# A change to a kernel

A Trainium2 kernel in Tile. Each change is traced through the code before it is run; then its result is given, and at the end why.

## The inputs

From the reference program:

~~~python
D_MODEL = 1024
BATCH = 1
SEQ = 1024
DEPTH = 2
N_MIXERS = 2
CONV_WIDTH = 3
HEAD_DIM = 64
N_Q_HEADS = D_MODEL // HEAD_DIM
N_KV_HEADS = 4
GROUP = N_Q_HEADS // N_KV_HEADS
WINDOW = 128
BLOCK = 128
D_FF = ((8 * D_MODEL // 3 + 255) // 256) * 256
QKV_WIDTH = (N_Q_HEADS + 2 * N_KV_HEADS) * HEAD_DIM
N_CONV_LAYERS = (DEPTH + 1) // 2
N_ATTN_LAYERS = DEPTH // 2
EPS = 1e-6
kernel_name = "hybrid_shortconv_swa_sink_alibi_swiglu"
_drawn_inputs = setup_inputs
def setup_inputs(seed: int = 0) -> dict:
    key = jax.random.key(seed)
    ks = jax.random.split(key, 14)
    f32 = jnp.float32
    d = D_MODEL
    def w(k, shape, fan_in):
        return jax.random.normal(k, shape, f32) * (fan_in ** -0.5)
    return {
        "x": jax.random.normal(ks[0], (BATCH, SEQ, d), f32),
        "conv_w_in": w(ks[1], (N_CONV_LAYERS, d, 3 * d), d),
        "conv_w": w(ks[2], (N_CONV_LAYERS, CONV_WIDTH, d), CONV_WIDTH),
        "conv_w_out": w(ks[3], (N_CONV_LAYERS, d, d), d),
        "attn_w_qkv": w(ks[4], (N_ATTN_LAYERS, d, QKV_WIDTH), d),
        "attn_q_gain": 1.0 + 0.05 * jax.random.normal(ks[5], (N_ATTN_LAYERS, HEAD_DIM), f32),
        "attn_k_gain": 1.0 + 0.05 * jax.random.normal(ks[6], (N_ATTN_LAYERS, HEAD_DIM), f32),
        "attn_sinks": 0.5 * jax.random.normal(ks[7], (N_ATTN_LAYERS, N_Q_HEADS), f32),
        "attn_w_o": w(ks[8], (N_ATTN_LAYERS, N_Q_HEADS * HEAD_DIM, d), N_Q_HEADS * HEAD_DIM),
        "norm_mixer": 1.0 + 0.05 * jax.random.normal(ks[9], (DEPTH, d), f32),
        "norm_ffn": 1.0 + 0.05 * jax.random.normal(ks[10], (DEPTH, d), f32),
        "ffn_w_gate_up": w(ks[11], (DEPTH, d, 2 * D_FF), d),
        "ffn_w_down": w(ks[12], (DEPTH, D_FF, d), D_FF),
    }
def setup_inputs(seed=0):
    import zlib
    import numpy as np
    out = dict(_drawn_inputs(seed))
    spreads = {}
    factors = {'attn_q_gain': 6.288, 'attn_k_gain': 6.275, 'attn_sinks': 200.0}
    for name, (base, spread) in spreads.items():
        noise = np.random.default_rng([zlib.crc32(name.encode()), seed]).standard_normal(out[name].shape)
        drawn = base * np.exp(spread * noise) if base else spread * noise
        out[name] = __import__('jax').numpy.asarray(drawn.astype(out[name].dtype))
    for name, factor in factors.items():
        out[name] = (out[name] * factor).astype(out[name].dtype)
    return out
~~~

## The kernel

This version passes the check below.

~~~python
from contextlib import ExitStack
import concourse.bass as bass
import concourse.tile as tile
from concourse import mybir
from concourse._compat import with_exitstack
F32 = mybir.dt.float32
F32R = mybir.dt.float32r
AF = mybir.ActivationFunctionType
ALU = mybir.AluOpType
P = 128
D = 1024
T = 1024
NK = D // P
NB = T // P
HD = 64
NH = 16
DFF = 2816
NF = DFF // P
NCONV = 3
EPS = 1e-6
MASKED = -1e30
PAIRS = [(i, 4 + i) for i in range(4)] + [(8 + i, 12 + i) for i in range(4)]
HEADS = [h for pair in PAIRS for h in pair]
SLOPES = [2.0 ** (-8.0 * (h + 1) / NH) for h in HEADS]
C_GAIN = 0
C_CONV = C_GAIN + 4 * NK
C_SINK = C_CONV + NCONV * NK
C_QG = C_SINK + NH
C_KG = C_QG + 1
C_INVS = C_KG + 1
C_NEGS = C_INVS + NH
C_ONES = C_NEGS + NH
C_HALF = C_ONES + 1
C_ID = C_HALF + 2
C_DIST = C_ID + P
C_END = C_DIST + 2 * P
LAG = 7
FFN_CHUNKS = [3, 3, 3, 3, 2, 2, 3, 3]
@with_exitstack
def trunk_kernel(ctx: ExitStack, tc: tile.TileContext, xT, small, w_in, w_out, w_qk, w_v, w_o, w_gu, w_dn, out):
    nc = tc.nc
    sb = ctx.enter_context(tc.tile_pool(name="sb", bufs=1))
    pm = ctx.enter_context(tc.tile_pool(name="pm", bufs=1, space=bass.MemoryType.PSUM))
    dve, act, pool, pe = nc.vector, nc.scalar, nc.gpsimd, nc.tensor
    uid = [0]
    def slot(tag, shape=(P, D), dtype=F32, bufs=1):
        uid[0] += 1
        return sb.tile(list(shape), dtype, tag=tag, name=f"{tag}_{uid[0]}", bufs=bufs)
    def pair_slot(tag):
        return slot(tag, (P, 2, D), F32R)
    def bank(tag):
        uid[0] += 1
        return pm.tile([P, 512], F32, tag=tag, name=f"{tag}_{uid[0]}", bufs=4 if tag == "acc" else 1)
    def plain(ap):
        return ap.bitcast(F32)
    class Weights:
        def __init__(self):
            self.raw = slot("WR", bufs=2)
            self.hi = self.lo = None
        def alloc(self):
            self.hi = slot("WH", dtype=F32R, bufs=2)
            self.lo = slot("WL", dtype=F32R, bufs=2)
        def load(self, src, k0, n):
            c = slice(k0 * P, (k0 + n) * P)
            nc.sync.dma_start(self.raw[:, c].rearrange("p (k c) -> p k c", c=P), src)
        def split(self, k0, n, hi_eng, lo_eng):
            c = slice(k0 * P, (k0 + n) * P)
            if self.hi is None:
                self.alloc()
            if hi_eng is act:
                act.copy(self.hi[:, c], self.raw[:, c])
            else:
                hi_eng.tensor_copy(self.hi[:, c], self.raw[:, c])
            lo_eng.tensor_tensor(self.lo[:, c], self.raw[:, c], plain(self.hi)[:, c], ALU.subtract)
    def load_w(src, n, hi_eng=act, lo_eng=dve):
        w = Weights()
        w.load(src, 0, n)
        w.split(0, n, hi_eng, lo_eng)
        return w
    SPARE = ("P0", "P1")
    class Acc:
        def __init__(self, tags=("acc", "acc")):
            self.parts = [(bank(tags[h]), slice(h * 512, h * 512 + 512)) for h in (0, 1)]
        def half(self, h):
            return self.parts[h][0]
    def product_step(ps, w, xs, k, first, last):
        wh = w.hi[:, k * P : (k + 1) * P]
        wl = w.lo[:, k * P : (k + 1) * P]
        for j in (0, 1):
            for h in (0, 1):
                c = slice(h * 512, h * 512 + 512)
                pe.matmul(ps.half(h), wh, xs[:, j, c], start=first and j == 0, stop=False)
            yield
        for h in (0, 1):
            c = slice(h * 512, h * 512 + 512)
            pe.matmul(ps.half(h), wl, xs[:, 0, c], start=False, stop=last)
        yield
    def product(ps, w, operands, n=None):
        n = n or len(operands)
        for k in range(n):
            yield from product_step(ps, w, operands[k], k, k == 0, k == n - 1)
    def run(gen):
        for _ in gen:
            pass
    def times(out_t, ps, in1):
        for src, c in ps.parts:
            dve.tensor_tensor(out_t[:, c], src, in1[:, c], ALU.mult)
    cst = slot("cst", (P, C_END))
    nc.scalar.dma_start(cst[:, :C_SINK], small[:, :C_SINK])
    X = [slot(f"X{k}") for k in range(NK)]
    ident = cst[:, C_ID : C_ID + P]
    ones = cst[:, C_ONES : C_ONES + 1]
    half = cst[:, C_HALF : C_HALF + 2]
    dist = cst[:, C_DIST : C_DIST + 2 * P]
    state = {}
    def finish_x(stage, m, first, hi_eng=act, ss_eng=pool):
        g = cst[:, C_GAIN + stage * NK + m : C_GAIN + stage * NK + m + 1]
        if first:
            state["xs"] = {}
        xs = pair_slot(f"XS{m}")
        state["xs"][m] = xs
        if hi_eng is act:
            act.activation(xs[:, 0, :], X[m], AF.Copy, scale=g)
        else:
            hi_eng.tensor_scalar(xs[:, 0, :], X[m], g, None, ALU.mult)
        dve.scalar_tensor_tensor(xs[:, 1, :], X[m], g, plain(xs[:, 0, :]), ALU.mult, ALU.subtract)
        if first:
            state["ss"] = slot("G1")
            act.activation(state["ss"], X[m], AF.Square)
        else:
            sq = slot("G2")
            act.activation(sq, X[m], AF.Square)
            ss_eng.tensor_tensor(state["ss"], state["ss"], sq, ALU.add)
    def rsqrt(y, m, shape):
        t = slot("rs_t", shape, bufs=2)
        act.activation(t, m, AF.Ln)
        act.activation(y, t, AF.Exp, scale=-0.5)
        dve.tensor_tensor(t, y, y, ALU.mult)
        dve.tensor_tensor(t, t, m, ALU.mult)
        dve.tensor_scalar(t, t, -0.5, 1.5, ALU.mult, ALU.add)
        dve.tensor_tensor(y, y, t, ALU.mult)
    def token_r():
        ss = state["ss"]
        ps = bank("P2")
        for b in range(NB):
            pe.matmul(ps[:, b : b + 1], ss[:, b * P : (b + 1) * P], ones, start=True, stop=True)
        m = slot("rs_m", (P, NB))
        dve.tensor_scalar(m, ps[:, 0:NB], 1.0 / D, EPS, ALU.mult, ALU.add)
        r = slot("r", (P, NB))
        rsqrt(r, m, (P, NB))
        state["mean"] = m
        return r
    def token_r_rows():
        ss = state["ss"]
        one = slot("s0", (P, P), F32R)
        dve.memset(plain(one), 1.0)
        hi, lo = slot("G3", dtype=F32R), slot("G4", dtype=F32R)
        m, t, rb = slot("G2"), slot("G5"), slot("G0")
        for h in range(2):
            c = slice(h * 512, h * 512 + 512)
            act.copy(hi[:, c], ss[:, c])
            dve.tensor_tensor(lo[:, c], ss[:, c], plain(hi)[:, c], ALU.subtract)
            ps = bank(("P2", "P3")[h])
            pe.matmul(ps, one, hi[:, c], start=True, stop=False)
            pe.matmul(ps, one, lo[:, c], start=False, stop=True)
            dve.tensor_scalar(m[:, c], ps, 1.0 / D, EPS, ALU.mult, ALU.add)
            act.activation(t[:, c], m[:, c], AF.Ln)
            act.activation(rb[:, c], t[:, c], AF.Exp, scale=-0.5)
            dve.tensor_tensor(t[:, c], rb[:, c], rb[:, c], ALU.mult)
            dve.scalar_tensor_tensor(t[:, c], t[:, c], -0.5, m[:, c], ALU.mult, ALU.mult)
            dve.scalar_tensor_tensor(rb[:, c], t[:, c], 1.5, rb[:, c], ALU.add, ALU.mult)
        return rb
    def add_x(m, ps, store=False):
        for src, c in ps.parts:
            dve.tensor_tensor(X[m][:, c], src, X[m][:, c], ALU.add)
            if store:
                nc.sync.dma_start(out[m * P : (m + 1) * P, c], X[m][:, c])
    def residual_tile(src, operands, m, stage=None, first=False, store=False):
        w = load_w(src, len(operands))
        ps = Acc()
        yield from product(ps, w, operands)
        add_x(m, ps, store)
        if stage is not None:
            finish_x(stage, m, first)
    def conv_layer():
        groups = [[0, 1], [2, 3, 4], [5, 6, 7]]
        z = {}
        def w_out_part(g, m):
            js = groups[g]
            last = g == 2
            run(
                residual_tile(
                    w_out[m][:, js[0] : js[-1] + 1, :],
                    [z[j] for j in js],
                    m,
                    stage=1 if last else None,
                    first=m == 0,
                )
            )
        def in_tile(m, tags=("acc", "acc")):
            ps = Acc(tags)
            run(product(ps, load_w(w_in[m], NK), xs))
            return ps
        ps_b, ps_x = Acc(), Acc()
        wb, wx = Weights(), Weights()
        for k in range(NK):
            if k % 2 == 0:
                wb.load(w_in[0][:, k : k + 2, :], k, 2)
                wb.split(k, 2, act, pool)
            nc.sync.dma_start(X[k], xT[k * P : (k + 1) * P, :])
            if k % 2 == 0:
                wx.load(w_in[2 * NK][:, k : k + 2, :], k, 2)
                wx.split(k, 2, act, pool)
            if k == 1:
                nc.scalar.dma_start(cst[:, C_SINK:], small[:, C_SINK:])
            finish_x(0, k, k == 0, hi_eng=dve, ss_eng=dve if k % 2 else pool)
            run(product_step(ps_b, wb, state["xs"][k], k, k == 0, k == NK - 1))
            run(product_step(ps_x, wx, state["xs"][k], k, k == 0, k == NK - 1))
        xs = [state["xs"][k] for k in range(NK)]
        rb = token_r_rows()
        ps_c = in_tile(NK, SPARE)
        for j in range(NK):
            if j > 0:
                ps_b = in_tile(j)
            t1 = slot(f"G{3 + j % 2}")
            times(t1, ps_b, rb)
            if j == 2:
                for m in range(NK):
                    w_out_part(0, m)
            if j == 5:
                for m in range(4):
                    w_out_part(1, m)
            if j > 0:
                ps_x = in_tile(2 * NK + j)
            u = slot(f"G{5 + j % 2}")
            times(u, ps_x, rb)
            dve.tensor_tensor(u, u, t1, ALU.mult)
            y = slot(f"G{7 + j % 2}")
            cw = [cst[:, C_CONV + w * NK + j : C_CONV + w * NK + j + 1] for w in range(NCONV)]
            act.activation(y, u, AF.Copy, scale=cw[2])
            for s in (1, 2):
                dve.scalar_tensor_tensor(
                    y[:, s:T], u[:, 0 : T - s], cw[2 - s], y[:, s:T], ALU.mult, ALU.add
                )
            dve.tensor_tensor(y, y, rb, ALU.mult)
            if j > 0:
                ps_c = in_tile(NK + j)
            times(y, ps_c, y)
            z[j] = pair_slot(f"A{j % 6}")
            act.copy(z[j][:, 0, :], y)
            dve.tensor_tensor(z[j][:, 1, :], y, plain(z[j][:, 0, :]), ALU.subtract)
        for m in range(4, NK):
            w_out_part(1, m)
        for m in range(NK):
            w_out_part(2, m)
    def ffn_layer(layer, next_stage):
        xs = [state["xs"][k] for k in range(NK)]
        chunks = []
        f = 0
        for n in FFN_CHUNKS:
            chunks.append(list(range(f, f + n)))
            f += n
        assert f == NF
        acts = {}
        last_chunk = len(chunks) - 1
        def down(c, m):
            fs = chunks[c]
            last = c == last_chunk
            run(
                residual_tile(
                    w_dn[layer, m][:, fs[0] : fs[-1] + 1, :],
                    [acts[f] for f in fs],
                    m,
                    stage=next_stage if last else None,
                    first=m == 0,
                    store=last and next_stage is None,
                )
            )
        def gate_up(m, tags=("acc", "acc")):
            ps = Acc(tags)
            run(product(ps, load_w(w_gu[layer, m], NK), xs))
            return ps
        gates = {0: gate_up(0)}
        ups = {0: Acc()}
        for n, _ in enumerate(product(ups[0], load_w(w_gu[layer, NF], NK), xs)):
            if n == 3 * NK // 2:
                rb = token_r_rows()
        gates[1] = gate_up(1, SPARE)
        for c, fs in enumerate(chunks):
            for n, f in enumerate(fs):
                if f not in gates:
                    gates[f] = gate_up(f)
                g = slot(f"G{3 + f % 2}")
                times(g, gates.pop(f), rb)
                state["silu"] = act.activation(g, g, AF.Silu)
                if f not in ups:
                    ups[f] = gate_up(NF + f)
                u = slot(f"G{5 + f % 2}")
                times(u, ups.pop(f), rb)
                dve.tensor_tensor(u, u, g, ALU.mult)
                acts[f] = pair_slot(f"A{f % 6}")
                act.copy(acts[f][:, 0, :], u)
                dve.tensor_tensor(acts[f][:, 1, :], u, plain(acts[f][:, 0, :]), ALU.subtract)
                if c > 0:
                    if c < last_chunk:
                        if n == 0:
                            for m in range(NK):
                                down(c - 1, m)
                    else:
                        lo = n * NK // len(fs)
                        hi = (n + 1) * NK // len(fs)
                        for m in range(lo, hi):
                            down(c - 1, m)
        for m in range(NK):
            down(last_chunk, m)
    def attention_layer():
        xs = [state["xs"][k] for k in range(NK)]
        sinks = slot("sinks", (P, NH))
        dve.tensor_tensor(sinks, cst[:, C_SINK : C_SINK + NH], cst[:, C_INVS : C_INVS + NH], ALU.mult)
        qkg = slot("qkg", (P, 1))
        dve.scalar_tensor_tensor(
            qkg, cst[:, C_QG : C_QG + 1], 1.0 / HD**0.5, cst[:, C_KG : C_KG + 1], ALU.mult, ALU.mult
        )
        def head_stats(sq):
            st = bank("acc")
            for b in range(NB):
                pe.matmul(st[:, 2 * b : 2 * b + 2], sq[:, b * P : (b + 1) * P], half, start=True, stop=True)
            return st
        def head_mean(st):
            m = slot("hr_m", (P, NB, 2), bufs=2)
            dve.scalar_tensor_tensor(
                m,
                st[:, 0 : 2 * NB].rearrange("p (b h) -> p b h", h=2),
                1.0 / HD,
                eps_r.unsqueeze(2).to_broadcast([P, NB, 2]),
                ALU.mult,
                ALU.add,
            )
            return m
        def head_log(m):
            y = slot("hr_y", (P, NB, 2), bufs=3)
            act.activation(y, m, AF.Ln)
            return y
        def head_guess(y, inv):
            act.activation(y, y, AF.Exp, scale=-0.5)
            t = slot("hr_t", (P, NB, 2), bufs=2)
            dve.tensor_tensor(t, y, y, ALU.mult)
            if inv is not None:
                dve.tensor_tensor(y, y, inv.unsqueeze(1).to_broadcast([P, NB, 2]), ALU.mult)
            return t
        def head_newton(y, t, m):
            dve.scalar_tensor_tensor(t, t, -0.5, m, ALU.mult, ALU.mult)
            dve.scalar_tensor_tensor(y, t, 1.5, y, ALU.add, ALU.mult)
        def head_r(m):
            y = head_log(m)
            head_newton(y, head_guess(y, None), m)
            return y
        vh = slot("A4", (P, NB, 256), F32R)
        vl = slot("A5", (P, NB, 256), F32R)
        def project_v(q):
            ps = []
            for i in range(4):
                if i % 2 == 0:
                    pb = bank("acc")
                ps.append(pb[:, (i % 2) * 256 : (i % 2) * 256 + 256])
                t = slice((4 * q + i) * P, (4 * q + i + 1) * P)
                for k in range(NK):
                    wh, wl = wv[k // 4]
                    c = slice((k % 4) * 256, (k % 4) * 256 + 256)
                    pe.matmul(ps[i], xs[k][:, 0, t], wh[:, c], start=k == 0, stop=False)
                    pe.matmul(ps[i], xs[k][:, 0, t], wl[:, c], start=False, stop=False)
                    pe.matmul(ps[i], xs[k][:, 1, t], wh[:, c], start=False, stop=k == NK - 1)
            return ps
        def keep_v(q, ps):
            for i in range(4):
                b = 4 * q + i
                act.activation(vh[:, b, :], ps[i], AF.Copy, scale=r[:, b : b + 1])
                dve.scalar_tensor_tensor(
                    vl[:, b, :], ps[i], r[:, b : b + 1], plain(vh[:, b, :]), ALU.mult, ALU.subtract
                )
        kz = {}
        def project_k(g):
            ps = Acc()
            run(product(ps, load_w(w_qk[NK + g], NK), xs))
            raw = slot(f"G{3 + g}")
            sq = slot(f"G{g}")
            for src, c in ps.parts:
                act.activation(raw[:, c], src, AF.Copy, scale=qkg)
                act.activation(sq[:, c], src, AF.Square)
            return raw, sq
        def keep_k(g, raw, y):
            wide = slot(f"G{5 + g}", (P, NB, 2, HD))
            dve.tensor_copy(wide, y.unsqueeze(3).to_broadcast([P, NB, 2, HD]))
            wide = wide.rearrange("p b h d -> p b (h d)")
            for q in range(2):
                pb = bank(("P0", "P1")[q])
                for b in range(4):
                    pe.matmul(pb[:, b * P : (b + 1) * P], wide[:, 4 * q + b, :], ident, start=True, stop=True)
                c = slice(q * 512, q * 512 + 512)
                dve.tensor_tensor(raw[:, c], raw[:, c], pb, ALU.mult)
            hi, lo = pair_slot(f"A{2 * g}"), pair_slot(f"A{2 * g + 1}")
            for e in range(2):
                rows = slice(e * HD, (e + 1) * HD)
                rest = slice((1 - e) * HD, (2 - e) * HD)
                act.copy(hi[rows, e, :], raw[rows, :])
                dve.tensor_copy(hi[rest, e, :], raw[rows, :])
                dve.tensor_tensor(lo[rows, e, :], raw[rows, :], plain(hi[rows, e, :]), ALU.subtract)
                dve.tensor_tensor(lo[rest, e, :], raw[rows, :], plain(hi[rows, e, :]), ALU.subtract)
            kz[g] = (hi, lo)
        Q = {}
        O = {}
        S = {}
        PT = {}
        def keep_q(i, acc):
            t = {}
            def part(h):
                if h == 0:
                    t["q"] = [slot(f"G{3 + i % 2}", dtype=F32R), slot(f"G{5 + i % 2}", dtype=F32R)]
                src, c = acc.parts[h]
                for e, q in enumerate(t["q"]):
                    rows = slice(e * HD, (e + 1) * HD)
                    rest = slice((1 - e) * HD, (2 - e) * HD)
                    act.copy(q[rows, c], src[rows, :])
                    dve.tensor_tensor(q[rest, c], src[rows, :], plain(q)[rows, c], ALU.subtract)
            def squares():
                t["sq"] = slot("G7")
                for src, c in acc.parts:
                    act.activation(t["sq"][:, c], src, AF.Square)
            def stats():
                t["st"] = head_stats(t["sq"])
            def mean():
                t["m"] = head_mean(t["st"])
                t["y"] = head_log(t["m"])
            def guess():
                t["t"] = head_guess(t["y"], cst[:, C_INVS + 2 * i : C_INVS + 2 * i + 2])
            def newton():
                head_newton(t["y"], t["t"], t["m"])
                Q[i] = (t["q"], t["y"])
            return [lambda: part(0), lambda: part(1), squares, stats, mean, guess, newton]
        def key_blocks(b):
            return [1] if b == 0 else [0, 1]
        def scores(i, b):
            hi, lo = kz[i // 4]
            k0 = max(b - 1, 0)
            n = (b + 1 - k0) * P
            t = slice(b * P, (b + 1) * P)
            kc = slice(k0 * P, (k0 + 2) * P)
            ps = bank("P0").rearrange("p (e c) -> p e c", e=2)
            for e, q in enumerate(Q[i][0]):
                pe.matmul(ps[:, e, :], q[:, t], hi[:, e, kc], start=True, stop=False)
                pe.matmul(ps[:, e, :], q[:, t], lo[:, e, kc], start=False, stop=True)
            S[i, b] = {"ps": ps, "n": n}
        def scores_out(i, b):
            u = S[i, b]
            s = u["s"] = slot(("s0", "s1", "G2")[(i * NB + b) % 3], (P, 2, 2 * P))
            if b == 0:
                dve.memset(s[:, :, 0:P], MASKED)
            lo = 2 * P - u["n"]
            skip = 1 if lo == 0 else 0
            for e in range(2):
                act.activation(
                    s[:, e, lo + skip :], u["ps"][:, e, skip : u["n"]], AF.Copy, scale=Q[i][1][:, b, e : e + 1]
                )
            dve.tensor_copy(s[:, :, 0], sinks[:, 2 * i : 2 * i + 2])
        def maxima(i, b):
            u = S[i, b]
            mx = u["mx"] = slot("mx", (P, 2), bufs=3)
            for e in range(2):
                se = u["s"][:, e, :]
                dve.tensor_tensor_reduce(se, se, dist, 1.0, -3e38, ALU.add, ALU.max, mx[:, e : e + 1])
            dve.tensor_tensor(mx, mx, cst[:, C_NEGS + 2 * i : C_NEGS + 2 * i + 2], ALU.mult)
        def exponents(i, b):
            u = S[i, b]
            den = u["den"] = slot("den", (P, 2), bufs=3)
            for e in range(2):
                se = u["s"][:, e, :]
                act.activation(
                    se, se, AF.Exp, bias=u["mx"][:, e : e + 1], scale=SLOPES[2 * i + e], accum_out=den[:, e : e + 1]
                )
        def divide(i, b):
            u = S[i, b]
            dve.reciprocal(u["den"], u["den"])
            if b > 0:
                pool.memset(u["s"][:, :, 0], 0.0)
            for e in range(2):
                se = u["s"][:, e, P if b == 0 else 1 :]
                dve.tensor_scalar(se, se, u["den"][:, e : e + 1], None, ALU.mult)
        def turn(i, b):
            s = S.pop((i, b))["s"]
            ps = bank("P1" if b % 2 else "P3").rearrange("p (k e c) -> p k e c", k=2, e=2)
            for kb in key_blocks(b):
                for e in range(2):
                    pe.transpose(ps[:, kb, e, :], s[:, e, kb * P : (kb + 1) * P], ident)
            PT[i, b] = ps
        def turn_hi(i, b):
            ps = PT[i, b]
            both = slot(f"G{b % 2}", (P, 2, 2, 2, P), F32R)
            f = key_blocks(b)[0]
            act.copy(both[:, 0, f:], ps[:, f:])
            PT[i, b] = (ps, both)
        def turn_lo(i, b):
            ps, both = PT[i, b]
            f = key_blocks(b)[0]
            dve.tensor_tensor(both[:, 1, f:], ps[:, f:], plain(both[:, 0, f:]), ALU.subtract)
        def values(i, b):
            both = PT.pop((i, b))[1]
            th, tl = both[:, 0], both[:, 1]
            kbs = key_blocks(b)
            g = slice((i // 4) * P, (i // 4) * P + P)
            ps = bank("P2")[:, 0 : 2 * P].rearrange("p (e c) -> p e c", e=2)
            for n, kb in enumerate(kbs):
                blk = b - 1 + kb
                first, last = n == 0, n == len(kbs) - 1
                pe.matmul(ps, vh[:, blk, g], th[:, kb], start=first, stop=False)
                pe.matmul(ps, vh[:, blk, g], tl[:, kb], start=False, stop=False)
                pe.matmul(ps, vl[:, blk, g], th[:, kb], start=False, stop=last)
            if b == 0:
                if i < 4:
                    O[i] = slot(f"G{8 + i}")
                elif i == 4:
                    both = slot("A1", (P, 2, D))
                    O[4], O[5] = both[:, 0, :], both[:, 1, :]
                elif i == 6:
                    O[6] = slot("G8")
                elif i == 7:
                    O[7] = slot("XS7", (P, 2, D))[:, 0, :]
            t = slice(b * P, (b + 1) * P)
            act.copy(O[i][0:HD, t], ps[0:HD, 0, :])
            dve.tensor_copy(O[i][HD:P, t], ps[HD:P, 1, :])
        units = [(i, b) for i in range(NK) for b in range(NB)]
        NU = len(units)
        pos = {"n": -LAG, "rate": 1}
        later = []
        def more(work):
            for _ in range(1):
                next(work, None)
        def step(work):
            n = pos["n"]
            pos["n"] += 1
            at = lambda d, f: f(*units[n - d]) if 0 <= n - d < NU else None
            at(0, scores)
            more(work)
            at(0, scores_out)
            at(2, turn)
            at(0, maxima)
            more(work)
            at(1, exponents)
            at(1, divide)
            at(2, turn_hi)
            at(2, turn_lo)
            at(3, values)
            more(work)
            for _ in range(pos["rate"]):
                if later:
                    later.pop(0)()
        o_split = {}
        def split_o(i, tag):
            o_split[i] = pair_slot(tag)
            act.copy(o_split[i][:, 0, :], O[i])
            pool.tensor_tensor(o_split[i][:, 1, :], O[i], plain(o_split[i][:, 0, :]), ALU.subtract)
        table = act.preload_act_table_set("natural_log_exp_and_others")
        tc.add_manual_dep(
            table.ins,
            state["silu"].ins.name,
            mybir.DependencyInfo(mybir.DependencyClass.NoSync, mybir.DependencyReason.DATA),
            reason="the set that serves the layer is loaded once, after the last Silu",
        )
        k0 = project_k(0)
        wv = []
        for q in range(2):
            raw = slot("WR", bufs=2)
            nc.sync.dma_start(raw.rearrange("p (k c) -> p k c", c=256), w_v[:, 4 * q : 4 * q + 4, :])
            hi = slot(f"G{8 + q}", dtype=F32R)
            lo = slot(f"G{10 + q}", dtype=F32R)
            dve.tensor_copy(hi, raw)
            dve.tensor_tensor(lo, raw, plain(hi), ALU.subtract)
            wv.append((hi, lo))
        r = token_r()
        eps_r = slot("eps_r", (P, NB))
        dve.tensor_scalar(eps_r, state["mean"], EPS, None, ALU.mult)
        k1 = project_k(1)
        m0 = head_mean(head_stats(k0[1]))
        y0 = head_r(m0)
        v_ps = project_v(0)
        keep_v(0, v_ps)
        keep_k(0, k0[0], y0)
        m1 = head_mean(head_stats(k1[1]))
        y1 = head_r(m1)
        v_ps = project_v(1)
        keep_v(1, v_ps)
        keep_k(1, k1[0], y1)
        w = load_w(w_qk[0], NK, dve, pool)
        acc = Acc()
        run(product(acc, w, xs))
        early = [0, 1, 2, 3, 4]
        late = [5, 6, 7]
        E = mybir.EngineType
        with tc.manual_schedule(engines={E.PE, E.Activation, E.DVE, E.Pool}):
            later += keep_q(0, acc)
            w = load_w(w_qk[1], NK, dve, pool)
            w_next = None
            for i in range(1, NK):
                acc = Acc()
                work = product(acc, w, xs)
                for k in range(NK):
                    if k == 0:
                        w_next = Weights()
                        if i + 1 < NK:
                            n_next = NK
                            w_next.load(w_qk[i + 1], 0, NK)
                        else:
                            n_next = len(early)
                            w_next.load(w_o[0][:, 0:n_next, :], 0, n_next)
                    if i == 6 and k == 0:
                        split_o(0, "A0")
                    step(work)
                    if i == NK - 1 and k in (1, 3, 5, 7):
                        split_o((k + 1) // 2, f"XS{(k - 1) // 2}")
                    if k in (3, 4, 5, 6) and 2 * (k - 3) < n_next:
                        w_next.split(2 * (k - 3), min(2, n_next - 2 * (k - 3)), dve, pool)
                run(work)
                later += keep_q(i, acc)
                w = w_next
            for m in range(NK):
                acc = Acc()
                work = product(acc, w, o_split, len(early))
                for k in range(len(early)):
                    if m + 1 < NK and k == 0:
                        w_next = Weights()
                        w_next.load(w_o[m + 1][:, 0 : len(early), :], 0, len(early))
                    step(work)
                    if m + 1 < NK and k in (1, 2, 3):
                        w_next.split(2 * (k - 1), 1 if k == 3 else 2, dve, pool)
                run(work)
                later.append(lambda m=m, acc=acc: add_x(m, acc))
                w = w_next
            while later:
                later.pop(0)()
            assert pos["n"] >= NU + 3
        for i in late:
            split_o(i, f"A{i - 3}")
        for m in range(NK):
            run(residual_tile(w_o[m][:, len(early) :, :], [o_split[i] for i in late], m, stage=3, first=m == 0))
    conv_layer()
    ffn_layer(0, 2)
    attention_layer()
    ffn_layer(1, None)
def _tiles(w):
    import numpy as np
    k, m = w.shape[0] // P, w.shape[1] // P
    return np.ascontiguousarray(w.reshape(k, P, m, P).transpose(2, 1, 0, 3))
def _small(inp):
    import numpy as np
    f = np.float32
    def cols(v):
        return v.reshape(-1, P).T
    c = np.zeros((P, C_END), f)
    gains = [inp["norm_mixer"][0], inp["norm_ffn"][0], inp["norm_mixer"][1], inp["norm_ffn"][1]]
    for s, g in enumerate(gains):
        c[:, C_GAIN + s * NK : C_GAIN + (s + 1) * NK] = cols(g)
    for w in range(NCONV):
        c[:, C_CONV + w * NK : C_CONV + (w + 1) * NK] = cols(inp["conv_w"][0, w])
    c[:, C_SINK : C_SINK + NH] = inp["attn_sinks"][0][HEADS][None, :]
    c[:, C_QG] = np.concatenate([inp["attn_q_gain"][0]] * 2)
    c[:, C_KG] = np.concatenate([inp["attn_k_gain"][0]] * 2)
    slopes = np.array(SLOPES, np.float64)
    c[:, C_INVS : C_INVS + NH] = (1.0 / slopes).astype(f)[None, :]
    c[:, C_NEGS : C_NEGS + NH] = (-slopes).astype(f)[None, :]
    c[:, C_ONES] = 1.0
    c[:HD, C_HALF] = 1.0
    c[HD:, C_HALF + 1] = 1.0
    c[:, C_ID : C_ID + P] = np.eye(P, dtype=f)
    d = np.arange(P)[:, None] + P - np.arange(2 * P)[None, :]
    c[:, C_DIST : C_DIST + 2 * P] = np.where((d >= 0) & (d < P), -d.astype(f), f(MASKED))
    c[:, C_DIST] = 0.0
    return c
def _layout(inp):
    import numpy as np
    qkv = inp["attn_w_qkv"][0]
    head_cols = np.concatenate([np.arange(h * HD, (h + 1) * HD) for h in HEADS])
    qk = np.concatenate([qkv[:, : NH * HD][:, head_cols], qkv[:, NH * HD : NH * HD + 256]], axis=1)
    wv = qkv[:, NH * HD + 256 :]
    return {
        "xT": np.ascontiguousarray(inp["x"][0].T),
        "small": _small(inp),
        "w_in": _tiles(inp["conv_w_in"][0]),
        "w_out": _tiles(inp["conv_w_out"][0]),
        "w_qk": _tiles(qk),
        "w_v": np.ascontiguousarray(wv.reshape(NK, P, 256).transpose(1, 0, 2)),
        "w_o": _tiles(inp["attn_w_o"][0][head_cols, :]),
        "w_gu": np.stack([_tiles(w) for w in inp["ffn_w_gate_up"]]),
        "w_dn": np.stack([_tiles(w) for w in inp["ffn_w_down"]]),
    }
_NAMES = ["xT", "small", "w_in", "w_out", "w_qk", "w_v", "w_o", "w_gu", "w_dn"]
def kernel(**inputs):
    import numpy as np
    import concourse.bacc as bacc
    from concourse.bass_utils import run_bass_kernel_spmd
    arrays = _layout({k: np.asarray(v) for k, v in inputs.items()})
    nc = bacc.Bacc("TRN2", target_bir_lowering=False, num_devices=1, dynamic_dma_scratch_size=1024)
    args = [
        nc.dram_tensor(f"in_{n}", arrays[n].shape, mybir.dt.from_np(arrays[n].dtype), kind="ExternalInput").ap()
        for n in _NAMES
    ]
    args.append(nc.dram_tensor("out_0", (D, T), F32, kind="ExternalOutput").ap())
    with tile.TileContext(nc) as tc:
        trunk_kernel(tc, *args)
    r = run_bass_kernel_spmd(nc, [{f"in_{n}": arrays[n] for n in _NAMES}], core_ids=[0])
    return np.ascontiguousarray(r.results[0]["out_0"].T)[None]
~~~

## The check

Each version is built for the chip and then run in the instruction-level simulator with its race detector on. The run must end, and the outputs must be finite and agree with the reference within bounds. A version can fail by a data race, a semaphore race, a deadlock, NaN or inf, wrong values, a read of memory that it has not written, or a refusal by the build. The simulator fills memory that was never written with NaN and refuses most reads of bytes that still belong to an earlier tile. Tile gives a tile its slot at its first write; tiles of one tag take their slots in the order in which the code first writes them, while other ready work may be reordered; a deadlock over slots is found when the kernel is built.

## Change 1, to the kernel above

~~~diff
--- before.py
+++ after.py
@@ -34,7 +34,7 @@
 C_ID = C_HALF + 2
 C_DIST = C_ID + P
 C_END = C_DIST + 2 * P
-LAG = 7
+LAG = 8
 FFN_CHUNKS = [3, 3, 3, 3, 2, 2, 3, 3]
 @with_exitstack
 def trunk_kernel(ctx: ExitStack, tc: tile.TileContext, xT, small, w_in, w_out, w_qk, w_v, w_o, w_gu, w_dn, out):
@@ -321,8 +321,8 @@
         dve.scalar_tensor_tensor(
             qkg, cst[:, C_QG : C_QG + 1], 1.0 / HD**0.5, cst[:, C_KG : C_KG + 1], ALU.mult, ALU.mult
         )
-        def head_stats(sq):
-            st = bank("acc")
+        def head_stats(sq, st=None):
+            st = st or bank("acc")
             for b in range(NB):
                 pe.matmul(st[:, 2 * b : 2 * b + 2], sq[:, b * P : (b + 1) * P], half, start=True, stop=True)
             return st
@@ -413,30 +413,40 @@
         PT = {}
         def keep_q(i, acc):
             t = {}
-            def part(h):
-                if h == 0:
+            def part(h, e):
+                if h == 0 and e == 0:
                     t["q"] = [slot(f"G{3 + i % 2}", dtype=F32R), slot(f"G{5 + i % 2}", dtype=F32R)]
                 src, c = acc.parts[h]
-                for e, q in enumerate(t["q"]):
-                    rows = slice(e * HD, (e + 1) * HD)
-                    rest = slice((1 - e) * HD, (2 - e) * HD)
-                    act.copy(q[rows, c], src[rows, :])
-                    dve.tensor_tensor(q[rest, c], src[rows, :], plain(q)[rows, c], ALU.subtract)
-            def squares():
-                t["sq"] = slot("G7")
-                for src, c in acc.parts:
-                    act.activation(t["sq"][:, c], src, AF.Square)
+                q = t["q"][e]
+                rows = slice(e * HD, (e + 1) * HD)
+                rest = slice((1 - e) * HD, (2 - e) * HD)
+                act.copy(q[rows, c], src[rows, :])
+                dve.tensor_tensor(q[rest, c], src[rows, :], plain(q)[rows, c], ALU.subtract)
+            def squares(h):
+                if h == 0:
+                    t["sq"] = slot("G7")
+                src, c = acc.parts[h]
+                act.activation(t["sq"][:, c], src, AF.Square)
             def stats():
-                t["st"] = head_stats(t["sq"])
+                head_stats(t["sq"], acc.half(0))
             def mean():
-                t["m"] = head_mean(t["st"])
+                t["m"] = head_mean(acc.half(0))
                 t["y"] = head_log(t["m"])
             def guess():
                 t["t"] = head_guess(t["y"], cst[:, C_INVS + 2 * i : C_INVS + 2 * i + 2])
             def newton():
                 head_newton(t["y"], t["t"], t["m"])
                 Q[i] = (t["q"], t["y"])
-            return [lambda: part(0), lambda: part(1), squares, stats, mean, guess, newton]
+            return [
+                lambda: squares(0),
+                lambda: part(0, 0),
+                lambda: part(0, 1),
+                lambda: squares(1),
+                lambda: (stats(), part(1, 0)),
+                lambda: (mean(), part(1, 1)),
+                guess,
+                newton,
+            ]
         def key_blocks(b):
             return [1] if b == 0 else [0, 1]
         def scores(i, b):
~~~

### Trace

1. The diff, hunk by hunk.
 - `LAG = 7` becomes 8, so `pos["n"]` starts at -8.
 - `head_stats(sq, st=None)` may now write into a bank that is passed in.
 - `part(h, e)` handles one head of one half per call. It touches tags G3 to G6 and both banks of `acc`.
 - `squares(h)` handles one half per call, on tag G7.
 - `stats` writes columns 0 to 15 of `acc.half(0)`, and `mean` reads them there.
 - The returned list has eight entries instead of seven, in a new order.

2. Does Q[0] exist before `scores(0, 0)`? Steps come in seven groups of eight (i = 1..7), then eight groups of five (m = 0..7), 96 in all.
 - Group i = 1 covers n = -8..-1 and pops eight entries, one at the end of each step. `newton` runs at the end of n = -1, and `scores(0, 0)` follows at n = 0.
 - Middle trip, i = 4: n = 16..23. keep_q(3) is popped there, and `scores(3, 0)` is at n = 24.
 - Last trip, i = 7: n = 40..47, popping keep_q(6). `scores(6, 0)` is at n = 48.
 - The final n is 88, so `assert pos["n"] >= NU + 3` (67) holds. The lag is consistent with the longer list.

3. Does a new query tile overwrite one still being read? Q[2] takes G3 and G5, as Q[0] did. Its first write is `part(0, 0)`, the second pop of group i = 3, at the end of n = 9. The last read of Q[0]'s tiles is `scores(0, 7)` at n = 7. The first write therefore comes after the old tile's last read in program order, and this closes.

4. Does `stats` destroy projection values that are still needed? Half 0 is read by `squares(0)`, `part(0, 0)` and `part(0, 1)`, entries 0 to 2. `stats` is entry 4 and precedes `part(1, 0)`, which reads the other bank.
 - `sq` is complete after entry 3, before the matmuls read it.
 - The matmuls use `start=True`. The PSUM page of the Trainium skill states that such a matmul clears the written-bits of the whole bank and overwrites its outputs. The projection group in that bank has already ended with `stop=last`, so no partial sum remains to be lost.
 - `head_mean` reads `st[:, 0 : 2 * NB]`, exactly the 16 columns written.
 - Operands keep their engines: PE writes PSUM, and ScalarE and VectorE read it. The values are right if this order can run.

5. `st = st or bank("acc")`: the two early calls pass no bank and still allocate one. The later call passes a tile object, and nothing printed makes such an object false. No fault is shown here.

6. How long does `acc` of keep_q(i) stay held? `bank` gives tag "acc" four buffers, and an `Acc` takes two. The last reads are now at entry 5, `lambda: (mean(), part(1, 1))`: `mean` reads half 0 and `part(1, 1)` reads half 1. In the old list `squares`, entry 2, was the last read of either half. While groups have eight steps, entry 5 lands at the sixth step, and the next group's product starts two steps later. Groups i = 2..7 therefore find two banks free.

7. Is that still so where the groups shrink to five steps? keep_q(7) is queued after i = 7. Its pops are:
 - n = 48: `squares(0)`; n = 49: `part(0, 0)`; n = 50: `part(0, 1)`; n = 51: `squares(1)`.
 - n = 52: `stats` and `part(1, 0)`.
 - n = 53: `mean` and `part(1, 1)`.
 - n = 54: `guess`; n = 55: `newton`.

 Group m = 0 covers n = 48..52 and group m = 1 covers n = 53..57. The product for m = 0 takes the two banks of i = 6, whose readers ended in group i = 7. Then `later.append(lambda m=m, acc=acc: add_x(m, acc))` puts add_x(0) behind `newton`, so it is popped at n = 56.

8. What is free when m = 1 begins at n = 53? Two banks belong to m = 0, held until add_x(0) at n = 56. Two belong to i = 7, with half 0 held until `mean` and half 1 until `part(1, 1)`, both popped at the end of n = 53. That is four of four held. In `step`, the first `more(work)` comes straight after `at(0, scores)` and issues the first matmuls into m = 1's `ps.half(0)` and `ps.half(1)`. Those first writes need slots, and every release lies later in program order.

9. Could another engine run ahead and release a bank anyway? The block is inside `tc.manual_schedule(engines={E.PE, E.Activation, E.DVE, E.Pool})`, so these engines keep the written order.
 - PE stops at the first matmul of m = 1, at n = 53. Behind it on PE sits `at(2, turn)`, the transposes for unit 51.
 - On VectorE, `turn_lo` for unit 51 needs those transposes and stands before the pop that holds `head_mean`.
 - On ScalarE, `turn_hi` for unit 51 needs them too and stands before the copy in `part(1, 1)`.
 - So `mean` waits on `turn_lo`, `turn_lo` on the transposes, the transposes on the blocked matmul, and the matmul on the release that `mean` and `part(1, 1)` would give. The chain is a cycle.

10. Do the old numbers avoid the cycle? With LAG 7, group i = 7 is n = 41..48 and m = 0 is n = 49..53. `squares` at n = 51 frees both i = 7 banks. The statistics bank is taken at n = 52 and read by `mean` at n = 53. m = 1 starts at n = 54 with two banks free. The old list closes one step before the need; the new one closes in the same step, after it.

11. Weighing: the data order inside keep_q, the tags and the lag all hold. The bank demand at n = 53 does not: the order is fixed, four banks are held, and the releases stand behind the waiting write. This happens on every schedule and before any value could be compared. The forecast is a deadlock over the "acc" slots, found when the kernel is built.

Verdict before the run: it deadlocks (chance of passing: 4 in 100).

### Result

The version deadlocked.

~~~text
DeadlockException: Deadlock detected!
Tile A2_1591_10700 (needed by I-10701, InstTensorCopy from kernel.py::569) is waiting for a slot of tag 'A2' of pool 'sb' (bufs=1); all of that tag's slots are held by A2_1001_7253.
Tile WR_1556_10402 (needed by I-10403, InstDMACopy from kernel.py::65) is waiting for a slot of tag 'WR' of pool 'sb' (bufs=2); all of that tag's slots are held by WR_1472_9936, WR_1515_10177.
Tile acc_1470_9934 (needed by I-9943, InstMatmult from kernel.py::92) is waiting for a slot of tag 'acc' of pool 'pm' (bufs=4); all of that tag's slots are held by acc_1355_9298, acc_1356_9299, acc_1426_9692, acc_1427_9693.
If the tiles on a line above must be live at the same time, raise bufs= for their tag or give some of them another tag.
  line 716, in kernel: with tile.TileContext(nc) as tc:
~~~

## Trying a fix

Steps 7 to 9 found this. `acc_1470_9934` is m = 1's first bank at n = 53; `acc_1355`/`acc_1356` belong to i = 7 and `acc_1426`/`acc_1427` to m = 0. A repair must put `mean` and `part(1, 1)` at n = 52, one entry earlier.

~~~diff
--- before.py
+++ after.py
@@ -441,6 +441,5 @@
                 lambda: squares(0),
                 lambda: part(0, 0),
-                lambda: part(0, 1),
-                lambda: squares(1),
+                lambda: (part(0, 1), squares(1)),
                 lambda: (stats(), part(1, 0)),
                 lambda: (mean(), part(1, 1)),
~~~

Seven entries put `stats` at n = 51 and `mean` with `part(1, 1)` at n = 52, so both banks of i = 7 are free before m = 1 asks at n = 53. `add_x(0)` moves to n = 55, before m = 2 at n = 58. `newton` ends at n = 54, before `scores(7, 0)` at n = 56. `part(0, 0)` and `part(0, 1)` keep their places, so G3 to G6 keep their order. The remaining risk is a fault in the values or in the reused bank that the deadlock hid. Chance of passing: 90 in 100.

The patched version passed the check.

The run confirms that seven entries clear the deadlock and that the check accepts values, tiles and the reused bank; the patched version was not run on a chip. The patch cures the fault and gives up one separate step, since `part(0, 1)` and `squares(1)` now share one. `LAG = 8` leaves a spare step. "A repair must put" the reads "one entry earlier" is too strong: faster popping would serve too.

## Why change 1 failed

The deciding rule is that the first write to a tile needs a free slot, so when all of that tag's slots are held, the last reader of an older tile that holds one must be able to run without waiting for that write. The limit comes from the code (`bufs=4` for "acc", two banks per `Acc`), the slot rule from the check's description. That the manual block fixes the order is likely, since no printed line defines `manual_schedule`.

Before the change `squares`, entry 2, was the last reader of the projection banks, and the statistics had a bank of their own that `mean` released at n = 53, one step before m = 1 began at n = 54.

On a chip. The build stops while the instructions are being ordered, so no program exists and nothing reaches a chip.

The trace in hindsight. The forecast was right. Step 8 decided it, counting four of four banks held at n = 53. Step 10's contrast with the old list recounts correctly.

One slip, in step 6: "the next group's product starts two steps later". Entry 5 is the sixth of eight steps, for example n = 45, and the next group starts at n = 48, three steps later. The conclusion there stands.

Step 9 takes "these engines keep the written order" from the name `manual_schedule`, which no printed line defines; the reported deadlock fits it. Step 5's doubt about `st or bank("acc")` is settled by the patched version, which keeps it and passed.

To carry over. When a change lengthens a queue of deferred readers that is drained one entry per step, recount for the shortest group whether the last reader of a bank is popped before the first write that needs its slot. Here groups shrink from eight steps to five, while the last reader moved from entry 2 to entry 5.
